# A change to a kernel

A Trainium2 kernel in raw Bass for eight cores. Each change is traced through the code before it is run; then its result is given, and at the end why.

## The inputs

From the reference program:

~~~python
D_MODEL = 2048
BATCH = 1
SEQ = 16384
DEPTH = 1
DEC_BATCH = 4
DEC_SEQ = 2048
PAST_LEN = 128
ATTN_WIDTH = D_MODEL // 2
HEAD_DIM = 64
N_HEADS = ATTN_WIDTH // HEAD_DIM
POOL_WIDTH = D_MODEL - ATTN_WIDTH
POOL_WINDOWS = (2, 4, 8, 16)
N_POOL_GROUPS = len(POOL_WINDOWS)
POOL_GROUP = POOL_WIDTH // N_POOL_GROUPS
DILATED_PATTERNS = ((128, 1), (512, 4), (2048, 16))
D_FF = 4 * D_MODEL
IN_WIDTH = 3 * ATTN_WIDTH + POOL_WIDTH
EPS = 1e-6
NEG = -1e30
kernel_name = "hybrid_dilated_attn_multiscale_pool_encoder"
def setup_inputs(seed: int = 0) -> dict:
    key = jax.random.key(seed)
    ks = jax.random.split(key, 11)
    f32 = jnp.float32
    x_prompt = jax.random.normal(ks[0], (BATCH, SEQ, D_MODEL), f32)
    x_sample = jax.random.normal(ks[1], (DEC_BATCH, DEC_SEQ, D_MODEL), f32)
    ln1_g = 1.0 + 0.02 * jax.random.normal(ks[2], (DEPTH, D_MODEL), f32)
    w_in = jax.random.normal(ks[3], (DEPTH, D_MODEL, IN_WIDTH), f32) * D_MODEL ** -0.5
    pool_w = jax.random.normal(ks[4], (DEPTH, N_POOL_GROUPS, POOL_GROUP, POOL_GROUP), f32) * POOL_GROUP ** -0.5
    pool_scale = 1.0 + 0.1 * jax.random.normal(ks[5], (DEPTH, POOL_WIDTH), f32)
    w_out = jax.random.normal(ks[6], (DEPTH, D_MODEL, D_MODEL), f32) * D_MODEL ** -0.5
    ln2_g = 1.0 + 0.02 * jax.random.normal(ks[7], (DEPTH, D_MODEL), f32)
    w1 = jax.random.normal(ks[8], (DEPTH, D_MODEL, D_FF), f32) * D_MODEL ** -0.5
    w2 = jax.random.normal(ks[9], (DEPTH, D_FF, D_MODEL), f32) * D_FF ** -0.5
    final_g = 1.0 + 0.02 * jax.random.normal(ks[10], (D_MODEL,), f32)
    return {"x_prompt": x_prompt, "x_sample": x_sample, "ln1_g": ln1_g, "w_in": w_in,
            "pool_w": pool_w, "pool_scale": pool_scale, "w_out": w_out, "ln2_g": ln2_g,
            "w1": w1, "w2": w2, "final_g": final_g}
~~~

## The kernel

This version passes the check below. Parts that the changes do not touch are left out, as marked.

~~~python
import contextlib
import numpy as np
import concourse.bass as bass
import concourse.mybir as mybir
from concourse.bass_utils import run_bass_kernel_spmd
F32 = mybir.dt.float32
BF16 = mybir.dt.bfloat16
U8 = mybir.dt.uint8
AF = mybir.ActivationFunctionType
ALU = mybir.AluOpType
D = 2048
DFF = 8192
EPS = 1e-6
NCORES = 8
KB = 1024
# ... lines 16 to 20 left out
NSTEP = 96
NSTEPS = 3 * NSTEP
NPAIR = 24
KINDS = (16, 1, 4)
def step_of(i):
    u, r = divmod(i, NSTEP)
# ... lines 27 to 35 stand in the diff
        done += WEIGHT.get(ev[0], 0)
        while k < len(space) and done * (sum(space) + 1) >= due * total:
            out.append(("AT", first + k))
            k += 1
            due += space[k] if k < len(space) else 0
    assert k == len(space), (first, k)
    return out
def stage_projection():
    evs = [("X", 0, c) for c in range(4)] + [("X", 1, 0), ("X", 1, 1)]
    def keys(s, following):
        for m in range(8):
            evs.extend([("K", s, m, 0), ("K", s, m, 1)])
            if m == 3:
                evs.extend([("S", s), ("R", s)])
            if m % 2 == 1 and following and (s or m in (3, 5)):
                evs.append(("X", s + 1, m // 2 if s else (m + 1) // 2))
    def values(s, following):
        for j in range(4):
            for n in range(2):
                evs.extend([("V", s, j, n, 0), ("V", s, j, n, 1)])
            if following:
                evs.append(("X", s + 1, j))
    def queries(u):
        for m in range(8):
            for half in range(2):
                evs.extend([("Q", u, m, half, 0), ("Q", u, m, half, 1)])
# ... lines 62 to 66 left out
    for s in range(2, 10):
# ... lines 68 to 71 left out
        values(s, own_end)
        if s == 8:
            evs.append(("XH",))
# ... lines 75 to 91 stand in the diff
        for half in range(2):
            a.append(("OP", u, m, half, 0))
            if last:
# ... lines 95 to 100 stand in the diff
        for f in range(32):
            for half in range(2):
                a += [("F1", u, 32 * hf + f, half, 0), ("F1", u, 32 * hf + f, half, 1)]
                if fn and f >= 8 and not hf:
                    a.append(fn.pop(0))
# ... lines 106 to 108 left out
        for m in range(16):
            for half in range(2):
                for p in range(4):
                    a.append(("F2", u, hf, m, half, p))
                    if p == 1 and hf and last:
                        a.append(("SQ2", u) + last)
                last = (m, half)
# ... lines 116 to 139 stand in the diff
    return out, len(p1)
ORDER, P1_LEN = program_order()
SPLIT = {"K": 2, "Q": 2, "V": 2, "U": 2, "OP": 2, "F1": 2, "F2": 4}
ON_ACT = ("V", "S", "R", "SH", "MX", "F1", "S2", "SF")
ON_DVE = ("K", "Q", "UH", "U", "OP", "F2")
def group_of(ev):
    return ev[:-1] if ev[0] in SPLIT else ev
def count_groups():
    no, bk, before, evicted = {}, {}, {}, {}
    turn = {}
    n = {"act": 0, "dve": 0}
    for pos, ev in enumerate(ORDER):
        if ev[0] not in ON_ACT and ev[0] not in ON_DVE:
            continue
        g = group_of(ev)
        if g not in no:
# ... lines 156 to 160 left out
            evicted[g] = (e, n[e])
            turn[bk[g]] = evicted[g]
        if pos < P1_LEN:
            end1 = (len(no), dict(n))
    return no, bk, before, evicted, end1
NO, BANK, BEFORE, EVICTED, END1 = count_groups()
def count_x():
    uses = {}
    for pos, ev in enumerate(ORDER):
        g = group_of(ev)
        if ev[0] in ("OP", "F2", "FN") and g not in uses:
# ... lines 172 to 175 left out
def count_w():
    tiles, first, last = {}, {}, {}
    for pos, ev in enumerate(ORDER):
# ... lines 179 to 190 left out
NWR = 6
# ... lines 192 to 205 left out
    def wait_ge(self, s, v):
        if v > 0 and self.seen.get(s.name, 0) < v:
            self.seen[s.name] = v
            self.e.wait_ge(s, v)
def build_program():
    nc = bass.Bass("TRN2", target_bir_lowering=False)
    def din(name, shape, dt=F32):
        return nc.dram_tensor(name, list(shape), dt, kind="ExternalInput").ap()
# ... lines 214 to 220 left out
    wtab_d = din("wtab", [8, 128, 1536])
    g1_d, g2_d, gf_d = din("g1", [128, 16]), din("g2", [128, 16]), din("gf", [128, 16])
    wq_d, wk_d, wu_d = din("wq", [8, 128, 2048]), din("wk", [8, 128, 2048]), din("wu", [8, 128, 2048])
    wv_d = din("wv", [2, 4, 128, 2048])
# ... lines 225 to 238 left out
    WTB = dsc("WTB", [8, 128, 1536], BF16)
# ... lines 240 to 242 left out
    def view(off, shape, dt):
        n = 1
        for v in shape[1:]:
            n *= v
        nbytes = n * (4 if dt == F32 else 2)
        assert off % 4 == 0 and off + nbytes <= TOP, (off, nbytes)
        ap = arena[:, off:off + nbytes].bitcast(dt)
        if len(shape) == 3:
            ap = ap.rearrange("p (a b) -> p a b", b=shape[2])
        elif len(shape) == 4:
            ap = ap.rearrange("p (a b c) -> p a b c", b=shape[2], c=shape[3])
        return ap
# ... lines 255 to 269 left out
    WQ = view(0, [128, 8, 16, 128], BF16)
# ... lines 271 to 274 left out
    WK = view(64 * KB, [128, 8, 16, 128], BF16)
# ... lines 276 to 281 left out
    WV = view(148 * KB, [128, 2, 16, 512], BF16)
# ... lines 283 to 285 left out
    WU = view(0, [128, 8, 16, 128], BF16)
    hU = [view(32 * KB + 16 * KB * k, [128, 16, 512], BF16) for k in range(3)]
    UTW = 1040
    ut = [view(80 * KB + 4160 * k, [128, UTW], F32) for k in range(2)]
    sa = view(80 * KB + 8320, [128, UTW], F32)
    xh = view(96 * KB, [128, 16, 48], F32)
    sqh = view(99 * KB, [128, 16, 48], F32)
# ... lines 293 to 304 stand in the diff
    tt = [view(130 * KB + 2 * KB * k, [128, 512], F32) for k in range(2)]
    sq = [view(134 * KB + 2 * KB * k, [128, 512], F32) for k in range(2)]
    rl = [view(138 * KB + 2 * KB * k, [128, 512], F32) for k in range(2)]
# ... lines 308 to 318 left out
    pt = [view(o + 2 * KB * k, [128, 1024], BF16) for k in range(NPT)]; o += 2 * KB * NPT
    rc = view(o, [128, 1024], F32); o += 4 * KB
    aost = view(o, [128, 1024], BF16); o += 2 * KB
# ... lines 322 to 328 stand in the diff
    c_wtb = sem("c_wtb")
    wk_ld, wq_ld, wu_ld = sems("wk_ld", 8), sems("wq_ld", 8), sem("wu_ld")
    wv_ld = sems("wv_ld", 2)
    x_ld = sems("x_ld", 2)
    sq_rdy, h_rdy, acc_op = sem("sq_rdy"), sem("h_rdy"), sem("acc_op")
    dn = sem("dn")
# ... lines 335 to 346 left out
    uh_cp, pl_d, pl_p = sem("uh_cp"), sem("pl_d"), sem("pl_p")
    mx_st = sems("mx_st", 2)
# ... lines 349 to 355 left out
    w_ld = sems("w_ld", NWR)
# ... lines 357 to 363 left out
    def evicted(q, g):
        e, n = EVICTED[g]
        q.wait_ge(ev_act if e == "act" else ev_dve, n)
    def end_of_projection(q):
        q.wait_ge(dn, END1[0])
        q.wait_ge(ev_act, END1[1]["act"])
        q.wait_ge(ev_dve, END1[1]["dve"])
    def free_h(s):
        if s in (2, 4):
            return NO["Q", s // 2, 7, 1] + 1
        return NO["V", s, 3, 1] + 1
# ... lines 375 to 389 left out
    for g in NO:
# ... lines 391 to 398 left out
    for g in XUSE:
        if g[0] == "OP" and g[2] > 0:
            nas += 1
            SQNO[g] = len(SQFREE)
            SQFREE.append((0, nas))
        elif g[0] == "F2" and g[2] == 1 and g[3] > 0:
            naf += 1
            SQNO[g] = len(SQFREE)
            SQFREE.append((1, naf))
    def sq_free(q, n):
        if n >= 2:
            which, count = SQFREE[n - 2]
# ... lines 411 to 417 stand in the diff
    def score_ops(i):
        u, hp, st, d, part = step_of(i)
        K, Q = kt[hp % 2], qt[hp % 2]
        Q16 = Q.rearrange("p h (c i) -> p h c i", i=64)
        ops = []
        if d == 1:
            for v in (2 * part, 2 * part + 1):
                S = bank(v % 2).rearrange("p (h c i) -> p h c i", h=2, i=16)
                if v == 0:
                    ops.append((K[:, 960 + 1024:960 + 1152], Q16[:, :, :, 56:64], S[:, :, :, 0:8]))
                    ops.append((K[:, 960:960 + 128], Q16[:, :, :, 0:8], S[:, :, :, 8:16]))
                else:
                    ops.append((K[:, 960 + 128 * v:960 + 128 * v + 128], Q16[:, :, :, 8 * (v - 1):8 * (v + 1)], S))
        elif d == 4:
            c = part
            Qr = Q[:, :, (c % 2) * 512:(c % 2) * 512 + 512].rearrange("p h (r w i) -> p w h r i", w=2, i=64)[:, c // 2]
            def keys(k):
                b = 768 + 512 * k + c
                return K[:, b:b + 509:4]
            S = bank(0).rearrange("p (h r i) -> p h r i", h=2, i=64)
            ops.append((keys(2), Qr[:, :, :, 32:64], S[:, :, :, 0:32]))
            ops.append((keys(0), Qr[:, :, :, 0:32], S[:, :, :, 32:64]))
            ops.append((keys(1), Qr, bank(1).rearrange("p (h r i) -> p h r i", h=2, i=64)))
        else:
            for ci in range(4):
                c = 2 * part + ci % 2 + 8 * (ci // 2)
                q0 = (c % 2) * 512 + (c // 2) * 64
                ops.append((K[:, c:c + 2033:16], Q[:, :, q0:q0 + 64],
                            bank(0)[:, 128 * ci:128 * ci + 128].rearrange("p (h i) -> p h i", h=2)))
            for c2 in range(2):
                c = 2 * part + c2
                two = Q16.rearrange("p h (b a c) i -> p h b a c i", b=2, a=2)[:, :, c2, :, part, :]
                ops.append((K[:, 2048 + c:2048 + c + 1017:8], two,
                            bank(1)[:, 256 * c2:256 * c2 + 256].rearrange("p (h a i) -> p h a i", h=2, a=2)))
        return ops
    def value_ops(i):
# ... lines 454 to 456 left out
        for hl in range(2):
            vc = slice(128 * hl, 128 * hl + 128)
            if d == 1:
                for v in (2 * part, 2 * part + 1):
                    for c2 in range(2):
                        at = 512 * (v % 2) + 256 * hl + 128 * c2
                        pv = P[:, at:at + 128]
# ... lines 464 to 478 left out
            else:
# ... lines 480 to 483 left out
                for c2 in range(2):
                    at = 512 + 256 * c2 + 128 * hl
# ... lines 486 to 489 left out
    def pe_program(e):
        q = Engine(e)
        def products(i):
# ... lines 493 to 502 left out
            for v, p, hl, c2, out in value_ops(i):
                if st == 0 and n:
                    q.wait_ge(o_rdy, 2 * (n - 1) + hl + 1)
                ins = e.matmul(out, lhsT=v, rhs=p, start=(st == 0 and (hl, c2) not in begun), stop=True,
                               skip_group_check=True)
                begun.add((hl, c2))
            ins.then_inc(pv_done, 1)
        def score(i):
# ... lines 511 to 518 left out
            for keys, queries, out in score_ops(i):
                ins = e.matmul(out, lhsT=keys, rhs=queries, start=True, stop=True, skip_group_check=True)
            ins.then_inc(sc_full, 1)
# ... lines 522 to 527 left out
        for ev in ORDER:
# ... lines 529 to 542 left out
            ins = None
            if kind == "K":
                s, m = ev[1:3]
                q.wait_ge(wk_ld[m], 16)
                for kc in range(8 * part, 8 * part + 8):
                    if kc % 4 == 0:
                        q.wait_ge(h_rdy, 4 * s + kc // 4 + 1)
                    ins = e.matmul(out, lhsT=WK[:, m, kc, :], rhs=hh_p[s % 2][:, kc, :],
                                   start=(kc == 0), stop=(kc == 15))
            elif kind == "Q":
                u, m, half = ev[1:4]
                q.wait_ge(wq_ld[m], 16)
                for kc in range(8 * part, 8 * part + 8):
                    ins = e.matmul(out, lhsT=WQ[:, m, kc, :], rhs=hh_p[half][:, kc, :],
                                   start=(kc == 0), stop=(kc == 15))
            elif kind == "V":
                s, j, n = ev[1:4]
                q.wait_ge(wv_ld[n], 64)
                for kc in range(8 * part, 8 * part + 8):
                    ins = e.matmul(out, lhsT=hh_p[s % 2][:, kc, 128 * j:128 * j + 128], rhs=WV[:, n, kc, :],
                                   start=(kc == 0), stop=(kc == 15))
            elif kind == "S":
                q.wait_ge(acc_op, 8 * (ev[1] + 1))
                ins = e.matmul(out, lhsT=ones_f[:], rhs=acc, start=True, stop=True)
            elif kind == "R":
                for j in range(4):
                    ins = e.matmul(out[:, j:j + 1], lhsT=acc[:, 128 * j:128 * j + 128],
                                   rhs=ones_f[:, 0:1], start=True, stop=True)
            elif kind == "SH":
                q.wait_ge(acch_op, 4)
                ins = e.matmul(out[:, 0:48], lhsT=ones_f[:], rhs=acch, start=True, stop=True)
            elif kind == "UH":
# ... lines 575 to 577 left out
                for kc in range(16):
                    ins = e.matmul(out[:, 0:48], lhsT=WU[:, m, kc, :], rhs=hh[:, kc, :],
                                   start=(kc == 0), stop=(kc == 15))
            elif kind == "U":
# ... lines 582 to 584 left out
                for kc in range(8 * part, 8 * part + 8):
                    ins = e.matmul(out, lhsT=WU[:, m, kc, :], rhs=hU[t % 3][:, kc, :],
                                   start=(kc == 0), stop=(kc == 15))
            elif kind == "MX":
                G, dtl, half = ev[1:4]
                q.wait_ge(pw_ld, 16)
                q.wait_ge(pl_p, 2 * G + 2)
                for cc in range(2):
                    ins = e.matmul(out, lhsT=pw[:, G % 4, cc, 128 * dtl:128 * dtl + 128],
                                   rhs=pooled[(2 * G + cc) % 4][:, 512 * half:512 * half + 512],
                                   start=(cc == 0), stop=(cc == 1))
            elif kind == "OP":
                u, m, half = ev[1:4]
                t = WNO["WO", u, m]
                q.wait_ge(w_ld[t % NWR], 16 * (t // NWR + 1))
                order = list(range(8, 16)) + list(range(8))
# ... lines 601 to 607 stand in the diff
                t = WNO["W1", u, f]
                q.wait_ge(w_ld[t % NWR], 16 * (t // NWR + 1))
                for kc in range(8 * part, 8 * part + 8):
# ... lines 611 to 617 stand in the diff
                q.wait_ge(as_op, 30 * (u + 1))
                ins = e.matmul(out, lhsT=ones_f[:], rhs=accs[half], start=True, stop=True)
            elif kind == "F2":
# ... lines 621 to 623 left out
                q.wait_ge(w_ld[t % NWR], 16 * (t // NWR + 1))
                for k in range(8 * part, 8 * part + 8):
                    if m == 0:
                        q.wait_ge(a_rdy, F1NO["F1", u, 32 * hf + k, half] + 1)
                    ins = e.matmul(out, lhsT=wr[t % NWR][:, k % 16, :], rhs=aT(u, k, half),
                                   start=(k == 0), stop=(k == 31))
            elif kind == "SF":
                u, half = ev[1:3]
                q.wait_ge(af_op, 30 * (u + 1))
                ins = e.matmul(out, lhsT=ones_f[:], rhs=accf[half], start=True, stop=True)
            if part == SPLIT.get(kind, 1) - 1:
                ins.then_inc(dn, 1)
    def act_program(e):
# ... lines 637 to 648 left out
        for ev in ORDER:
# ... lines 650 to 653 left out
            if kind == "X":
                n = 4 * ev[1] + ev[2]
                q.wait_ge(x_ld[n % 2], 16 * (n // 2 + 1))
                for k in range(2):
                    t = 2 * n + k
                    if t >= 2:
                        q.wait_ge(acc_op, sums_of(t - 2))
# ... lines 661 to 674 left out
            elif kind == "S":
                q.wait_ge(dn, NO[g] + 1)
                e.activation(out=lnrow, in_=bank(BANK[g]), func=AF.Ln, scale=1.0 / D,
                             bias=epsc[0:128, 0:1]).then_inc(ev_act, 1)
            elif kind == "R":
                s = ev[1]
                q.wait_ge(dn, NO[g] + 1)
                e.activation(out=lnr, in_=bank(BANK[g])[:, 0:4], func=AF.Ln, scale=1.0 / D,
                             bias=epsc[0:128, 0:1]).then_inc(ev_act, 1)
                evicted(q, ("S", s))
                if s >= 2:
                    evicted(q, ("Q", s // 2 - 1, 7, 1) if s - 2 < 6 else ("K", s - 2, 7))
# ... lines 687 to 689 left out
                evicted(q, g)
                e.activation(out=rv[:, 4 * s:4 * s + 4], in_=lnr, func=AF.Exp, scale=-0.5).then_inc(rv_rdy, 1)
            elif kind == "V":
                s, j, n = ev[1:4]
                vt = 4 * s + j
                q.wait_ge(dn, NO[g] + 1)
# ... lines 696 to 701 left out
                e.activation(out=vst[vt % 2][:, 8 * n:8 * n + 8, 0:64],
                             in_=bank(BANK[g]).rearrange("p (a b) -> p a b", b=64), func=AF.Copy,
                             scale=rv[:, vt:vt + 1]).then_inc(ev_act, 1)
            elif kind == "SH":
                q.wait_ge(dn, NO[g] + 1)
                e.activation(out=acch, in_=bank(BANK[g])[:, 0:48], func=AF.Ln, scale=1.0 / D,
                             bias=epsc[0:128, 0:1]).then_inc(ev_act, 1)
                evicted(q, g)
                e.activation(out=rh, in_=acch, func=AF.Exp, scale=-0.5).then_inc(rh_rdy, 1)
            elif kind == "MX":
                G, dtl, half = ev[1:4]
                mo = 2 * G + dtl
                q.wait_ge(dn, NO[g] + 1)
                if half == 0:
                    end_of_projection(q)
                    q.wait_ge(c_ld[3], 16)
                    q.wait_ge(mx_st[mo % 2], 16 * (mo // 2))
                e.activation(out=mxs[mo % 2][:, 512 * half:512 * half + 512], in_=bank(BANK[g]), func=AF.Copy,
                             scale=psc[:, mo % 8:mo % 8 + 1]).then_inc(ev_act, 1)
            elif kind == "SQ1":
# ... lines 722 to 724 left out
                evicted(q, g)
                if m == 0:
                    q.wait_ge(c_ld[1], 16)
                    if u:
                        evicted(q, ("F2", u - 1, 1, 15, 1))
# ... lines 730 to 741 stand in the diff
                u, m, half = ev[1:4]
                g = ("F2", u, 1, m, half)
                x = xk(m, half) if u == 2 else xb[XUSE[g] % NXB]
# ... lines 745 to 753 left out
                    e.dma_start(out=X2D[u, m, half], in_=x).then_inc(xb_st[XUSE[g] % NXB], 16)
            elif kind == "F1":
                n = F1NO[g]
# ... lines 757 to 762 stand in the diff
                buf = accs[half] if kind == "S2" else accf[half]
                q.wait_ge(dn, NO[g] + 1)
                e.activation(out=buf, in_=bank(BANK[g]), func=AF.Ln, scale=1.0 / D,
                             bias=epsc[0:128, 0:1]).then_inc(ev_act, 1)
                evicted(q, g)
# ... lines 768 to 771 left out
    def dve_program(e):
        q = Engine(e)
        adds = 0
# ... lines 775 to 785 left out
        for ev in ORDER:
# ... lines 787 to 790 left out
            if kind == "X":
# ... lines 792 to 794 left out
                if s >= 2:
                    q.wait_ge(dn, free_h(s - 2))
                    if s < 8:
                        q.wait_ge(hb_st[s % 2], 16 * (s // 2))
                for k in range(4):
                    ins = e.tensor_scalar(out=hh_p[s % 2][:, 4 * c + k, :], in0=xc[n % 2][:, k, :],
                                          scalar1=g1[:, 4 * c + k:4 * c + k + 1], scalar2=None, op0=ALU.mult)
                ins.then_inc(h_rdy, 1)
                for k in range(2):
                    t = 2 * n + k
                    q.wait_ge(sq_rdy, t + 1)
                    if t % 8:
                        q.wait_ge(acc_op, sums_of(t) - 1)
                        e.tensor_tensor(out=accw, in0=sqx[0] if t % 8 == 1 else accw, in1=sqx[k],
                                        op=ALU.add).then_inc(acc_op, 1)
                if c == 3:
                    q.wait_ge(acc_op, 8 * s + 7)
                    if s:
                        q.wait_ge(dn, NO["R", s - 1] + 1)
                    e.tensor_tensor(out=acc, in0=accw[:, 0, :], in1=accw[:, 1, :], op=ALU.add).then_inc(acc_op, 1)
            elif kind == "K":
                s, m = ev[1:3]
                q.wait_ge(dn, NO[g] + 1)
# ... lines 818 to 830 left out
            elif kind == "Q":
                u, m, half = ev[1:4]
                n = 8 * u + m
                q.wait_ge(dn, NO[g] + 1)
# ... lines 835 to 851 left out
            elif kind == "V":
# ... lines 853 to 855 left out
                if copies:
                    evicted(q, g)
# ... lines 858 to 867 left out
            elif kind == "XH":
                q.wait_ge(xh_ld, 16)
                for kc in range(16):
                    ins = e.tensor_scalar(out=hh[:, kc, :], in0=xh[:, kc, :], scalar1=g1[:, kc:kc + 1],
                                          scalar2=None, op0=ALU.mult)
                ins.then_inc(hh_rdy, 1)
            elif kind == "UH":
                q.wait_ge(dn, NO[g] + 1)
                q.wait_ge(rh_rdy, 1)
                e.tensor_tensor(out=uh[:, ev[1], :], in0=bank(BANK[g])[:, 0:48], in1=rh,
                                op=ALU.mult).then_inc(ev_dve, 1)
            elif kind == "U":
                u, m, half = ev[1:4]
                n = 8 * u + m
                t = ut[n % 2]
                q.wait_ge(dn, NO[g] + 1)
                q.wait_ge(ru_ld[u % 2], 16 * (u // 2 + 1))
                if half == 0 and n >= 2:
                    q.wait_ge(pl_p, n - 1)
                e.tensor_tensor(out=t[:, 8 + 512 * half:520 + 512 * half], in0=bank(BANK[g]), in1=rrU[u % 2][:, half, :],
                                op=ALU.mult).then_inc(ev_dve, 1)
                if half == 0:
# ... lines 890 to 910 stand in the diff
                        adds += 1
                    q.wait_ge(pl_d, adds)
                    if n >= 4:
                        q.wait_ge(dn, NO["MX", (n - 4) // 2, 1, 1] + 1)
                    e.scalar_tensor_tensor(out=pooled[n % 4], in0=mean, scalar=1.0 / w, in1=t[:, 8:1032],
                                           op0=ALU.mult, op1=ALU.subtract).then_inc(pl_p, 1)
# ... lines 917 to 934 left out
            elif kind == "OP":
                k = XUSE[g]
                q.wait_ge(dn, NO[g] + 1)
                q.wait_ge(xb_ld[k % NXB], 16 * (k // NXB + 1))
                e.tensor_tensor(out=xb[k % NXB], in0=bank(BANK[g]), in1=xb[k % NXB], op=ALU.add).then_inc(ev_dve, 1)
            elif kind == "F2":
                u, hf, m, half = ev[1:5]
                n = F2NO[g]
                q.wait_ge(dn, NO[g] + 1)
# ... lines 944 to 963 left out
    def pool_program(e):
        q = Engine(e)
        tiles = 0
        def weight_tile(t):
            if t >= NWR:
                q.wait_ge(dn, WLAST[t - NWR])
            key = WLIST[t]
            if key[0] == "WO":
                src = wo_d[key[2]]
            elif key[0] == "W1":
                src = w1_d[key[2]]
            else:
                src = w2_d[key[2], key[3], key[4]]
            e.dma_start(out=wr[t % NWR], in_=src.rearrange("p (a b) -> p a b", b=128)).then_inc(w_ld[t % NWR], 16)
        def add_keys(n):
# ... lines 979 to 983 left out
            e.dma_start(out=KT[2 * k:2 * k + 2, :, r:r + 512].rearrange("m p r -> p m r"), in_=kdup[n % 2],
                        accum_op=ALU.add).then_inc(ka_st[n % 2], 16)
        def add_values(vt):
# ... lines 987 to 991 left out
            r = ROW_L3 + 512 * (s - 6) + 128 * j
            e.dma_start(out=VA[r:r + 128, :], in_=vdup[n % 2], accum_op=ALU.add).then_inc(va_st, 16)
        e.memset(ones_f[:], 1.0).then_inc(c_one, 1)
# ... lines 995 to 1000 stand in the diff
            g = group_of(ev)
            whole = kind not in SPLIT or ev[-1] == SPLIT[kind] - 1
            if kind == "X" and ev[1:] == (1, 3):
# ... lines 1004 to 1016 stand in the diff
                    add_values(4 * s - 1)
            elif kind == "V" and ev[3:] == (0, 0):
                s, j = ev[1:3]
# ... lines 1020 to 1024 left out
                if s in (6, 7):
                    m = 4 * (s - 6) + j
                    q.wait_ge(dn, NO["Q", 2, 7, 1] + 1)
                    e.dma_start(out=WU[:, m], in_=wu_d[m].rearrange("p (a b) -> p a b", b=128)).then_inc(wu_ld, 16)
            elif kind == "XH":
                q.wait_ge(sqh_rdy, 1)
                for k, w in enumerate((8, 4, 2, 1)):
                    q.wait_ge(acch_op, k)
                    o = acch.unsqueeze(1) if w == 1 else sqh[:, 0:w, :]
                    e.tensor_tensor(out=o, in0=sqh[:, 0:w, :], in1=sqh[:, w:2 * w, :], op=ALU.add).then_inc(acch_op, 1)
                q.wait_ge(acc_op, 80)
# ... lines 1036 to 1040 left out
            elif kind == "UH" and ev[1] == 7:
                evicted(q, g)
                for t in range(NWR):
                    weight_tile(t)
                tiles = NWR
            elif kind == "SQ1" and ev[2] > 0:
# ... lines 1047 to 1051 left out
                e.tensor_tensor(out=accs[half], in0=accs[half], in1=sq[SQNO[g] % 2], op=ALU.add).then_inc(as_op, 1)
            elif kind == "SQ2" and ev[2] > 0:
# ... lines 1054 to 1057 left out
                e.tensor_tensor(out=accf[half], in0=accf[half], in1=sq[SQNO["F2", u, 1, m, half] % 2],
                                op=ALU.add).then_inc(af_op, 1)
            elif kind == "F1" and whole:
                u, f, half = ev[1:4]
                n = F1NO[g]
                evicted(q, g)
                if f == 0 and half == 0:
                    q.wait_ge(dn, NO["U", 2, 7, 1] + 1)
                if f % 32 == 0 and (u or f):
                    before = ("F2", u, 0, 15, 1) if f else ("F2", u - 1, 1, 15, 1)
                    q.wait_ge(dn, NO[before] + 1)
                if f % 32 == 16:
                    q.wait_ge(dn, NO["OP", u, 15, 1] + 1)
                e.tensor_tensor(out=aT(u, f, half), in0=rl[n % 2], in1=rl[n % 2], op=ALU.mult).then_inc(a_rdy, 1)
            elif kind == "F2" and whole:
                u, hf, m, half = ev[1:5]
                k, n = XUSE[g], F2NO[g]
                evicted(q, g)
                q.wait_ge(xb_ld[k % NXB], 16 * (k // NXB + 1))
                o = xb[k % NXB]
                if u == 2 and hf == 1:
# ... lines 1079 to 1081 left out
                    q.wait_ge(dn, NO["F1", 2, 63, 1] + 1)
                e.tensor_tensor(out=o, in0=xb[k % NXB], in1=tt[n % 2], op=ALU.add).then_inc(xa_rdy, 1)
            while whole and g in NO and tiles >= NWR and tiles < len(WLIST) and WLAST[tiles - NWR] <= NO[g] + 1:
                weight_tile(tiles)
                tiles += 1
    def sp_program(e):
        q = Engine(e)
        def x_chunk(n):
# ... lines 1090 to 1095 stand in the diff
            evicted(q, ("K", s, 7))
            rows = [HOME[SEQ[s] // 2] + 512 * (s % 2)]
            if s in (4, 5):
                rows.append(ROW_R2 + 512 * (s % 2))
# ... lines 1100 to 1106 left out
        def store_values(vt):
            s, j = vt // 4, vt % 4
            evicted(q, ("V", s, j, 1))
# ... lines 1110 to 1119 left out
        def store_queries(n):
            q.wait_ge(ev_dve, EVICTED["Q", n // 8, n % 8, 1][1])
            e.dma_start(out=QT[n // 8, n % 8], in_=qst[n % 4]).then_inc(q_st[n % 4], 16)
        def load_h(t):
            if t >= 3:
                q.wait_ge(dn, NO["U", (t - 3) // 2, 7, (t - 3) % 2] + 1)
            q.wait_ge(hb_st[t % 2], 16 * 3)
            e.dma_start(out=hU[t % 3], in_=HB[t].rearrange("p (a b) -> p a b", b=512)).then_inc(hu_ld[t % 3], 16)
        def load_rows(u):
            if u == 2:
                evicted(q, ("U", 0, 7, 1))
            q.wait_ge(rr_st[0], 16 * 3)
            q.wait_ge(rr_st[1], 16 * 3)
            e.dma_start(out=rrU[u % 2], in_=RRD[2 * u:2 * u + 2].rearrange("a p t -> p a t")).then_inc(ru_ld[u % 2], 16)
        def store_mixed(mo):
            evicted(q, ("MX", mo // 2, mo % 2, 1))
            e.dma_start(out=CAT[mo // 8, 8 + mo % 8], in_=mxs[mo % 2]).then_inc(mx_st[mo % 2], 16)
        def load_pair(n):
            u, hp = divmod(n, 8)
# ... lines 1139 to 1147 left out
            e.dma_start(out=wt[n % 2], in_=WTB[hp]).then_inc(wt_ld[n % 2], 16)
        def load_v1(n, part):
            u, hp = divmod(n, 8)
# ... lines 1151 to 1158 left out
        def load_v4(n, part):
            u, hp = divmod(n, 8)
# ... lines 1161 to 1166 left out
        def load_v16(n, part):
            u, hp = divmod(n, 8)
# ... lines 1169 to 1180 left out
        def store_heads(n):
            q.wait_ge(o_rdy, 2 * n + 2)
            e.dma_start(out=CAT[n // 8, n % 8], in_=aost).then_inc(ao_st, 16)
# ... lines 1184 to 1191 stand in the diff
            else:
# ... lines 1193 to 1199 stand in the diff
                return
            g = XLIST[k]
            if k >= NXB:
# ... lines 1203 to 1211 left out
            if g[0] == "OP":
                u, m, half = g[1:4]
                src = xt_d[2 * u + half][:, m, :]
            elif g[0] == "F2":
# ... lines 1216 to 1218 left out
                src = X1D[u, m, half]
            else:
# ... lines 1221 to 1223 left out
                src = X2D[u, m, half]
            e.dma_start(out=xb[k % NXB], in_=src).then_inc(xb_ld[k % NXB], 16)
# ... lines 1226 to 1244 left out
        values = queries = mixed = heads = 0
        for ev in ORDER:
# ... lines 1247 to 1252 left out
            elif kind == "K" and ev[3] == 0:
# ... lines 1254 to 1256 left out
                elif m == 1:
                    while values < 4 * s:
                        store_values(values)
                        values += 1
                if m == 1:
                    if s < 6:
                        q.wait_ge(h_rdy, 4 * s + 4)
# ... lines 1264 to 1269 left out
            elif kind == "Q" and ev[4] == 0:
# ... lines 1271 to 1275 left out
                while half and queries < 8 * u + m:
                    store_queries(queries)
                    queries += 1
            elif kind == "V" and ev[4] == 1 and ev[3] == 0:
                s, j = ev[1:3]
                if j == 0:
# ... lines 1282 to 1285 left out
                    elif s:
                        while queries < 8 * (s // 2 + 1):
                            store_queries(queries)
                            queries += 1
                while values < 4 * s + j:
                    store_values(values)
                    values += 1
                if s == 9 and j == 1:
# ... lines 1294 to 1299 left out
                    q.wait_ge(h_rdy, 40)
                    q.wait_ge(sq_rdy, 80)
                    load_h(1)
# ... lines 1303 to 1308 stand in the diff
                q.wait_ge(dn, NO["V", 8, 3, 1] + 1)
                e.dma_start(out=xh, in_=xh_d).then_inc(xh_ld, 16)
            elif kind == "SH":
                while values < 40:
# ... lines 1313 to 1315 left out
                e.dma_start(out=edge, in_=edge_d).then_inc(ed_ld, 16)
# ... lines 1317 to 1322 left out
                q.wait_ge(c_wtb, 16)
# ... lines 1324 to 1332 left out
            elif kind == "U" and ev[4] == 1:
# ... lines 1334 to 1341 left out
                    elif half == 0:
                        load_h(5)
            elif kind == "MX" and ev[3] == 1:
# ... lines 1345 to 1353 stand in the diff
                i = ev[1]
                n, st = divmod(i - 2, 12)
                if n >= 0:
                    if st >= 1:
                        p, k = divmod(st - 1, 3)
# ... lines 1359 to 1368 left out
                        load_v4(n, 3)
                    if st == 0 and n and n + 1 < NPAIR:
                        load_pair(n + 1)
# ... lines 1372 to 1381 stand in the diff
                if m == 1:
                    for quarter in (2, 3, 0):
                        load_cat(u + 1, quarter)
                elif m == 13:
                    while heads < 8 * u + 16:
                        store_heads(heads)
                        heads += 1
                    load_cat(u + 1, 1)
# ... lines 1390 to 1419 left out
def _wtab():
# ... lines 1421 to 1423 left out
    for h in range(16):
        hl, out = h % 2, w[h // 2]
        for d, n, col in ((1, 16, 0), (4, 4, 512)):
            wide = 256 // n
            for c in range(n):
                cls = 2 * (c % 8) + c // 8 if n == 16 else c
                j = (n * np.arange(wide // 2) + cls)[None, :].astype(np.float64)
# ... lines 1431 to 1455 left out
def kernel(x_prompt, x_sample, ln1_g, w_in, pool_w, pool_scale, w_out, ln2_g, w1, w2, final_g):
# ... lines 1457 to 1480 left out
    for c in range(NCORES):
# ... lines 1482 to 1497 left out
        edge = np.zeros((128, 12, 16), dtype=np.float32)
# ... lines 1499 to 1506 left out
        in_maps.append(dict(common, xt=xt, xh=xh, vx=vx, mab=mab, edge=edge))
# ... lines 1508 to 1520 left out
~~~

## The check

Each version is built for the chip and then run in the instruction-level simulator with its race detector on. The run must end, and the outputs must be finite and agree with the reference within bounds. A version can fail by a data race, a semaphore race, a deadlock, NaN or inf, wrong values, a read of memory that it has not written, or a refusal by the build. The simulator fills memory that was never written with NaN and refuses most reads of bytes that still belong to an earlier tile.

## Change 1, to the kernel above

~~~diff
--- before.py
+++ after.py
@@ -27,9 +27,9 @@
     hp, st = divmod(r, 12)
     return u, hp, st, KINDS[st % 3], st // 3
 WEIGHT = {"K": 8, "Q": 8, "V": 8, "U": 8, "OP": 8, "F1": 8, "F2": 8, "MX": 2, "UH": 2, "S2": 2, "SF": 2}
-def spread(dense, first, end):
+def spread(dense, first, end, rest):
     total = sum(WEIGHT.get(ev[0], 0) for ev in dense)
-    space = [2 if k % 12 == 2 else 1 for k in range(first, end)]
+    space = [rest if k % 12 == 2 else 1 for k in range(first, end)]
     out, k, done, due = [], 0, 0, 1
     for ev in dense:
         out.append(ev)
@@ -75,17 +75,26 @@
     evs.append(("SH",))
     return evs
 def stage_pooling():
-    evs = [("UH", m) for m in range(8)]
+    evs, pool = [("UH", m) for m in range(8)], []
     for G in range(12):
         u, g = divmod(G, 4)
         tiles = [(0, 0), (1, 0), (0, 1), (1, 1)] if u and not g else [(0, 0), (0, 1), (1, 0), (1, 1)]
         for n, (mm, half) in enumerate(tiles):
-            evs += [("U", u, 2 * g + mm, half, 0), ("U", u, 2 * g + mm, half, 1)]
+            for p in range(2):
+                evs.append(("U", u, 2 * g + mm, half, p))
+                if pool:
+                    evs.append(pool.pop(0))
+            if half:
+                pool += [("PO", 2 * G + mm, lvl) for lvl in range(g + 2)]
             if n == 0 and G >= 2:
                 evs.append(("MX", G - 2, 1, 1))
             elif n and G:
                 evs.append(("MX", G - 1, (n - 1) // 2, (n - 1) % 2))
-    return evs
+            if pool and n:
+                evs.append(pool.pop(0))
+            if len(pool) > 6:
+                evs.append(pool.pop(0))
+    return evs, pool
 def stage_unit(u):
     a, last = [], None
     for m in range(16):
@@ -95,6 +104,8 @@
                 a.append(("SQ1", u) + last)
             a.append(("OP", u, m, half, 1))
             last = (m, half)
+            if u == 0 and m in (2, 3):
+                a.append(("MX", 11, m - 2, half))
     a.append(("SQ1", u) + last)
     fn = [("FN", u - 1, m, half) for m in range(16) for half in range(2)] if u else []
     for hf in range(2):
@@ -116,24 +127,23 @@
         if hf:
             a += [("SQ2", u) + last, ("SF", u, 0), ("SF", u, 1)]
     return a
-PRE = 10
+PRE = 3
 def program_order():
     p1 = stage_projection()
-    pb = stage_pooling()
-    out = p1 + pb[:16] + spread(pb[16:], 0, NSTEP)
+    pb, pool = stage_pooling()
+    out = p1 + pb[:16] + spread(pb[16:], 0, NSTEP, 4)
     at = NSTEP
     for k in range(PRE):
         out.append(("AT", at + k))
         if k == 0:
             out.append(("MX", 10, 1, 1))
-        if k == 5:
-            out += [("MX", 11, dtl, half) for dtl in range(2) for half in range(2)]
+    out += pool
     at += PRE
     for u in range(3):
         d = stage_unit(u)
         end = min((u + 2) * NSTEP + 2, NSTEPS + 2)
         if end > at:
-            out += spread(d[:-50], at, end) + d[-50:]
+            out += spread(d[:-50], at, end, 2) + d[-50:]
             at = end
         else:
             out += d
@@ -293,12 +303,12 @@
     hh = view(102 * KB, [128, 16, 48], BF16)
     acch = view(104 * KB, [128, 48], F32)
     rh = view(104 * KB + 256, [128, 48], F32)
-    edge = view(120 * KB, [128, 12, 16], F32)
-    pooled = [view(122 * KB + 2 * KB * k, [128, 1024], BF16) for k in range(4)]
+    edge = view(95 * KB, [128, 12, 16], F32)
+    pooled = [view((122, 124, 146, 148)[k] * KB, [128, 1024], BF16) for k in range(4)]
     pw = view(130 * KB, [128, 4, 2, 256], BF16)
-    mxs = [view(134 * KB + 2 * KB * k, [128, 1024], BF16) for k in range(2)]
-    rrU = [view(138 * KB + 4 * KB * k, [128, 2, 512], F32) for k in range(2)]
-    uh = view(146 * KB, [128, 8, 48], F32)
+    mxs = [view(138 * KB + 2 * KB * k, [128, 1024], BF16) for k in range(2)]
+    rrU = [view((134, 142)[k] * KB, [128, 2, 512], F32) for k in range(2)]
+    uh = view(93 * KB, [128, 8, 48], F32)
     R = [view(32 * KB * k, [128, 16, 1024], BF16) for k in range(3)]
     wr = [view(96 * KB + 4 * KB * k, [128, 16, 128], BF16) for k in range(NWR)]
     xb = [view(120 * KB + 2 * KB * k, [128, 512], F32) for k in range(NXB)]
@@ -322,7 +332,7 @@
     assert o <= TOP, o
     def xk(m, half):
         n = 2 * m + half
-        base = 32 * KB * ((2 + 1) % 3) if n < 16 else 150 * KB
+        base = 32 * KB * ((2 + 2) % 3) if n < 16 else 150 * KB
         return view(base + 2 * KB * (n % 16), [128, 512], F32)
     c_ld = sems("c_ld", 6)
     c_one = sem("c_one")
@@ -411,7 +421,7 @@
             q.wait_ge(af_op if which else as_op, count)
     def aT(u, f, half):
         f %= 32
-        reg = R[(u + 2) % 3] if f < 16 else R[u % 3]
+        reg = R[u % 3] if f < 16 else R[(u + 1) % 3]
         return reg[:, f % 16, 512 * half:512 * half + 512]
     def acc_bank(hl, c2):
         return bank(2 + 2 * hl + c2)
@@ -601,7 +611,7 @@
                 for k in range(8 * part, 8 * part + 8):
                     kc = order[k]
                     q.wait_ge(cat_ld[kc // 4], 16 * (u + 1))
-                    ins = e.matmul(out, lhsT=wr[t % NWR][:, kc, :], rhs=R[u % 3][:, kc, 512 * half:512 * half + 512],
+                    ins = e.matmul(out, lhsT=wr[t % NWR][:, kc, :], rhs=R[(u + 1) % 3][:, (kc + 8) % 16, 512 * half:512 * half + 512],
                                    start=(k == 0), stop=(k == 15))
             elif kind == "F1":
                 u, f, half = ev[1:4]
@@ -611,7 +621,7 @@
                     if f == 0:
                         q.wait_ge(h2_rdy, OPNO["OP", u, kc, half] + 1)
                     ins = e.matmul(out, lhsT=wr[t % NWR][:, kc, :],
-                                   rhs=R[(u + 1) % 3][:, kc, 512 * half:512 * half + 512],
+                                   rhs=R[(u + 2) % 3][:, kc, 512 * half:512 * half + 512],
                                    start=(kc == 0), stop=(kc == 15))
             elif kind == "S2":
                 u, half = ev[1:3]
@@ -730,12 +740,11 @@
                     e.activation(out=accs[half], in_=x, func=AF.Square).then_inc(s2_rdy, 1)
                 else:
                     n = SQNO[g]
-                    if n < 2:
-                        q.wait_ge(mx_st[0], 16 * 12)
-                        q.wait_ge(mx_st[1], 16 * 12)
                     sq_free(q, n)
                     e.activation(out=sq[n % 2], in_=x, func=AF.Square).then_inc(s2_rdy, 1)
-                e.activation(out=R[(u + 1) % 3][:, m, 512 * half:512 * half + 512], in_=x, func=AF.Copy,
+                if u == 0 and m == 8:
+                    q.wait_ge(pl_p, 24)
+                e.activation(out=R[(u + 2) % 3][:, m, 512 * half:512 * half + 512], in_=x, func=AF.Copy,
                              scale=g2[:, m:m + 1]).then_inc(h2_rdy, 1)
                 e.dma_start(out=X1D[u, m, half], in_=x).then_inc(xb_st[XUSE[g] % NXB], 16)
             elif kind == "SQ2":
@@ -757,6 +766,9 @@
                 q.wait_ge(dn, NO[g] + 1)
                 if n >= 2:
                     q.wait_ge(a_rdy, n - 1)
+                else:
+                    q.wait_ge(mx_st[0], 16 * 12)
+                    q.wait_ge(mx_st[1], 16 * 12)
                 e.activation(out=rl[n % 2], in_=bank(BANK[g]), func=AF.Relu).then_inc(ev_act, 1)
             elif kind in ("S2", "SF"):
                 u, half = ev[1:3]
@@ -890,21 +902,24 @@
                     evicted(q, ("UH", m))
                     e.tensor_copy(out=t[:, 0:8], in_=uh[:, m, 16 * u:16 * u + 8]).then_inc(uh_cp, 1)
                     e.tensor_copy(out=t[:, 1032:1040], in_=uh[:, m, 16 * u + 8:16 * u + 16]).then_inc(uh_cp, 1)
+            elif kind == "PO":
+                n, lvl = ev[1:3]
+                u, m = divmod(n, 8)
+                t, G, w = ut[n % 2], n // 2, 2 << (m // 2)
+                if lvl == 0:
+                    q.wait_ge(uh_cp, 2 * n + 2)
+                    evicted(q, ("U", u, m, 1))
+                    q.wait_ge(pl_p, n)
                 else:
-                    G, w = n // 2, 2 << (m // 2)
-                    q.wait_ge(uh_cp, 2 * n + 2)
-                    evicted(q, g)
-                    q.wait_ge(pl_p, n)
-                    for lvl in range(m // 2 + 1):
-                        src = sa if lvl else t
-                        wide = UTW + 1 - (2 << lvl)
-                        if lvl:
-                            q.wait_ge(pl_d, adds)
-                        e.tensor_tensor(out=sa[:, 0:wide], in0=src[:, 0:wide], in1=src[:, 1 << lvl:wide + (1 << lvl)],
-                                        op=ALU.add).then_inc(pl_d, 1)
-                        adds += 1
+                    q.wait_ge(pl_d, adds)
+                if lvl <= m // 2:
+                    src = sa if lvl else t
+                    wide = UTW + 1 - (2 << lvl)
+                    e.tensor_tensor(out=sa[:, 0:wide], in0=src[:, 0:wide], in1=src[:, 1 << lvl:wide + (1 << lvl)],
+                                    op=ALU.add).then_inc(pl_d, 1)
+                    adds += 1
+                else:
                     q.wait_ge(ed_ld, 16)
-                    q.wait_ge(pl_d, adds)
                     mean = sa[:, 8 - w // 2:1032 - w // 2]
                     for k, cols in enumerate((mean[:, 0:8], mean[:, 1016:1024])):
                         e.tensor_tensor(out=cols, in0=cols, in1=edge[:, G, 8 * k:8 * k + 8], op=ALU.mult).then_inc(pl_d, 1)
@@ -995,6 +1010,8 @@
         e.memset(ones_b[:], 1.0).then_inc(c_one, 1)
         e.memset(epsc[:], EPS).then_inc(c_one, 1)
         for m in range(8):
+            if m == 2:
+                q.wait_ge(h_rdy, 3)
             e.dma_start(out=WK[:, m], in_=wk_d[m].rearrange("p (a b) -> p a b", b=128)).then_inc(wk_ld[m], 16)
         for ev in ORDER:
             kind = ev[0]
@@ -1004,13 +1021,16 @@
                 q.wait_ge(h_rdy, 8)
                 for m in range(8):
                     e.dma_start(out=WQ[:, m], in_=wq_d[m].rearrange("p (a b) -> p a b", b=128)).then_inc(wq_ld[m], 16)
-                for n in range(2):
-                    for ch in range(4):
-                        e.dma_start(out=WV[:, n, 4 * ch:4 * ch + 4, :],
-                                    in_=wv_d[n, ch].rearrange("p (a b) -> p a b", b=512)).then_inc(wv_ld[n], 16)
-                e.dma_start(out=WTB, in_=wtab_d).then_inc(c_wtb, 16)
+            elif kind == "Q" and ev[1] == 0 and ev[3:] == (0, 0):
+                m = ev[2]
+                n, ch = divmod(m, 4)
+                q.wait_ge(dn, NO["K", 1, 7] + 1 + 2 * m)
+                e.dma_start(out=WV[:, n, 4 * ch:4 * ch + 4, :],
+                            in_=wv_d[n, ch].rearrange("p (a b) -> p a b", b=512)).then_inc(wv_ld[n], 16)
             elif kind == "K" and ev[3] == 0:
                 s, m = ev[1:3]
+                if s == 2 and m == 0:
+                    e.dma_start(out=WTB, in_=wtab_d).then_inc(c_wtb, 16)
                 if s in (6, 7) and m >= 5:
                     add_keys(4 * (s - 4) + m - 5)
                 if s in (7, 8) and m == 1:
@@ -1090,6 +1110,8 @@
             if n >= 2:
                 q.wait_ge(h_rdy, n - 1)
                 q.wait_ge(sq_rdy, 2 * (n - 1))
+            if n == 4:
+                q.wait_ge(wk_ld[4], 16)
             c = n % 4
             e.dma_start(out=xc[n % 2], in_=xt_d[n // 4][:, 4 * c:4 * c + 4, :]).then_inc(x_ld[n % 2], 16)
         def store_keys(s):
@@ -1184,8 +1206,10 @@
         def load_cat(u, quarter):
             if u:
                 q.wait_ge(dn, NO["F1", u - 1, 63, 1] + 1)
+            elif quarter < 2:
+                q.wait_ge(dn, NO["U", 2, 7, 0] + 1)
             else:
-                q.wait_ge(dn, NO["U", 2, 7, 1] + 1)
+                q.wait_ge(dn, NO["U", 1, 7, 0] + 1)
             if quarter < 2:
                 n = 8 * u + 4 * quarter + 3
                 q.wait_ge(ao_st, 16 * (n + 1))
@@ -1193,7 +1217,7 @@
                 for k in range(2):
                     q.wait_ge(mx_st[k], 16 * (4 * u + 2 * (quarter - 1)))
             c = 4 * quarter
-            e.dma_start(out=R[u % 3][:, c:c + 4, :],
+            e.dma_start(out=R[(u + 1) % 3][:, (c + 8) % 16:(c + 8) % 16 + 4, :],
                         in_=CAT[u, c:c + 4].rearrange("m p t -> p m t")).then_inc(cat_ld[quarter], 16)
         def load_x(k):
             if k >= len(XLIST):
@@ -1303,6 +1327,7 @@
                     q.wait_ge(dn, NO["K", 9, 7] + 1)
                     load_h(2)
                     evicted(q, ("K", 9, 7))
+                    q.wait_ge(acc_op, 80)
                     load_rows(0)
                     load_rows(1)
             elif kind == "XH":
@@ -1345,9 +1370,8 @@
                 while mixed < 2 * ev[1] + ev[2] + 1:
                     store_mixed(mixed)
                     mixed += 1
-                if mixed == 24:
-                    q.wait_ge(pl_p, 24)
-                    q.wait_ge(dn, NO["MX", 11, 1, 1] + 1)
+                if mixed == 22:
+                    q.wait_ge(dn, NO["MX", 10, 1, 1] + 1)
                     for k in range(3):
                         load_x(k)
             elif kind == "AT":
@@ -1372,10 +1396,12 @@
                     if st == 2 and heads < n:
                         store_heads(heads)
                         heads += 1
-                if i == NSTEP + 3:
-                    for quarter in (2, 3, 0):
-                        load_cat(0, quarter)
-                if i == NSTEP + 5:
+                if i == NSTEP - 12:
+                    load_cat(0, 2)
+                    load_cat(0, 3)
+                if i == NSTEP + 1:
+                    load_cat(0, 0)
+                if i == NSTEP + 2:
                     load_cat(0, 1)
             elif kind == "F2" and ev[5] == 0 and ev[2] == 1 and ev[1] < 2 and ev[4] == 0:
                 u, m = ev[1], ev[3]
~~~

### Trace

1. The hunks in order.
- `spread` takes `rest`, the due-weight of every twelfth attention step.
- `stage_pooling` adds events `("PO", n, lvl)` from a list `pool`, and returns its remainder.
- `stage_unit` moves the four MX 11 events into unit 0's OP stream.
- `PRE` goes from 10 to 3; `program_order` emits the remaining `pool` after the PRE steps.
- Views: `edge` at 95 KB, `pooled` at 122/124/146/148 KB, `mxs` at 138, `rrU` at 134/142, `uh` at 93. `xk` and the `R` roles rotate by one.
- ACT: the `mx_st` waits move from SQ1 to F1, and a `pl_p` 24 wait is added at unit 0, m 8.
- DVE: the pooling arithmetic leaves the `U` half-1 branch for a `PO` branch, using `uh_cp`, `pl_p`, `pl_d`, `sa`, `ut`.
- Pool queue: WK loads from m 2 wait on `h_rdy` 3; WV loads are paced by Q; the WTB load is moved.
- SP: `x_chunk(4)` waits on `wk_ld[4]`; `load_cat` has new waits and an R rotation; `load_rows` waits on `acc_op` 80; `load_x` starts at `mixed == 22`; the `load_cat` triggers are earlier.

2. `spread` appends every dense event in order and inserts AT events between them. It therefore does not alter the relative order of U, PO and MX. An event missing from WEIGHT counts 0, so PO adds no weight. The final `assert k == len(space)` relies on `done` reaching `total`, where the left side is total*(sum+1). The last `due` before k ends is at most 1 + sum. The assertion holds.

3. The PO level count. For group g, `range(g + 2)` gives g+1 adds and one final level. On DVE `m // 2` equals g, so levels 0..g add and level g+1 takes the else branch. That branch still ends with `.then_inc(pl_p, 1)`. One increment of `pl_p` per n is kept, after the last level.

4. The block that moved had been inside the U event, so every pooling finished in DVE program order before the next U. The remaining wait is in U: `if half == 0 and n >= 2: q.wait_ge(pl_p, n - 1)`. It protects `ut[n % 2]` against the pooling of n-2. Question: is the last PO of n-2 always placed before U of n, half 0? Both run on DVE, and the Trainium skill states that the DVE queue is strict FIFO, so a wait there on a later DVE increment cannot be met.

5. The list by hand. Each U part appends the U event first and then pops one PO; after a tile with n ≥ 1 one more is popped. Sizes:
- G=0 (2 levels): tile 1 pushes 2, pops to 1; tile 2 empties it; tile 3 pushes 2, pops to 1.
- G=1 (3 levels): tile 0 empties; tile 1 pushes 3, pops to 2; tile 2 empties; tile 3 pushes 3, pops to 2.
- G=2 (4 levels): tile 0 empties; tile 1 pushes 4, pops to 3; tile 2 pops three to 0; tile 3 pushes 4, pops to 3.
- G=3 (5 levels): tile 0 pops two to 1; tile 1 p=0 empties; push 5 for n=6, pop to 4; tile 2 pops two and one to 1; tile 3 p=0 empties; push 5 for n=7, pop (7,0), leaving (7,1)..(7,4).

Through G=3 the order is (0,0),(0,1),(1,0),(1,1), and each n-2 is empty in time: for n=7 (tile 2 of G=3), PO of n=5 does not exist in the list after G=3 tile 1.

6. That last count for n=5: its four levels were pushed at G=2 tile 3, one popped there, two at G=3 tile 0, one at tile 1 p=0. So (5,3) precedes U(0,7,0). It closes.

7. G=4 is u=1, g=0, with tiles `[(0, 0), (1, 0), (0, 1), (1, 1)]`.
- Tile 0, U(1,0,0): n=8, needs `pl_p` 7, given by PO(6,4), which came at G=3 tile 3 p=0. Pops: (7,1) after part 0, (7,2) after part 1. For n==0 of the loop no extra pop is made (`if pool and n`), and `len(pool) > 6` is false.
- Tile 1, U(1,1,0): event part 0, then (7,3); event part 1, then (7,4).

The DVE number is n = 8*1+1 = 9, so the wait is `pl_p` ≥ 8. Poolings 0..6 give 7; the eighth increment is the `scalar_tensor_tensor` of PO(7,4), which stands after both parts of U(1,1,0).

8. Could the wait be dropped by the cache in `wait_ge`? The largest earlier DVE wait on `pl_p` is 7 (PO(7,0) waits n=7, U n=8 waits 7). `seen` is below 8, so the instruction is emitted. Could the U branch run later than its part 1? The DVE loop's first lines (787 to 790) are left out. The loop walks ORDER, and at either part of U(1,1,0) the PO(7,4) event is still ahead. Could another engine raise `pl_p`? The printed code increments it only in this branch.

Finding: DVE waits at U(1,1,0) for an increment issued further down its own queue. The wait is also a real need, since n=9 overwrites `ut[1]`, which PO(7,4) still reads through `in1=t[:, 8:1032]`. After DVE stops, the U bank is never evicted and PE, ACT, SP and Pool come to rest on it. The same pattern stands at G=8.

9. The projection changes come earlier in time. WK m 2 waits for `h_rdy` 3, which needs x chunks 0..2; these need no WK. `x_chunk(4)` waits for `wk_ld[4]`, which follows from those. No cycle. WV chunk m waits for K 1 plus 2m groups, so at Q m the earlier Q groups suffice, two per m; V comes after. That closes.

10. Views. `sa` ends at 81920+8320+4160 = 94400 bytes, below `uh` at 95232. `uh` is 1536 bytes and ends at 96768, below `edge` at 97280, which is 768 bytes and ends at 98048, below `xh` at 98304. `rrU[0]` 134–138, `mxs` 138–142, `rrU[1]` 142–146 and `pooled` 146–150 KB do not meet. The `rrU` load now waits on `acc_op` 80; the projection buffers' places there are left out.

11. `load_x` at `mixed == 22` writes 120–126 KB over `pooled[0]` and `pooled[1]`. Poolings 22 and 23 use slots 2 and 3, and the wait on `NO["MX", 10, 1, 1] + 1` covers the last reads of slots 0 and 1. It closes. The `R` rotation is consistent across `load_cat`, OP, F1 and SQ1, with `(kc + 8) % 16` on both sides.

12. Weighing. The self-wait at U(1,1,0) depends on no timing: the order is fixed by `stage_pooling` and DVE runs in order. Nothing in the printed projection code offers an earlier certain fault; a race over left-out buffers there stays only possible. The forecast is that the run stops with DVE waiting for `pl_p` to reach 8 while it stands at 7.

Verdict before the run: it deadlocks (chance of passing: 4 in 100).

### Result

The version deadlocked.

~~~text
DeadlockException: Deadlock detected!
simulate(): machine quiescent with 5 timeline(s) still parked — deadlock:
  Core 0: DVE waits for an instruction of its own.
  Core 0: DVE is stuck at I-29636 (EventSemaphore, just before kernel.py:899): pl_p (Sem173) is 7 and must be >= 8. DVE I-29646 (TensorScalarPtr, kernel.py:930) would add 1, but comes 10 instructions after this wait, on the same engine; 16 more instructions would add to it.
  Core 0: PE is stuck at I-4671 (EventSemaphore, just before kernel.py:603): pl_p (Sem173) is 7 and must be >= 8. DVE I-29646 (TensorScalarPtr, kernel.py:930) would add 1, but comes 10 instructions after I-29636, where DVE is stuck; 16 more instructions would add to it.
  Core 0: PL is stuck at I-31718 (EventSemaphore, just before kernel.py:992): dn (Sem132) is 267 and must be >= 331. PE I-4673 (Matmult, kernel.py:603) would add 1, but comes 2 instructions after I-4671, where PE is stuck; 749 more instructions would add to it.
  Core 0: ACT is stuck at I-25326 (EventSemaphore, just before kernel.py:729): dn (Sem132) is 267 and must be >= 268. PE I-4673 (Matmult, kernel.py:603) would add 1, but comes 2 instructions after I-4671, where PE is stuck; 749 more instructions would add to it.
  Core 0: SP is stuck at I-34916 (EventSemaphore, just before kernel.py:1177): pv_done (Sem195) is 28 and must be >= 29. PE I-4693 (Matmult, kernel.py:516) would add 1, but comes 22 instructions after I-4671, where PE is stuck; 259 more instructions would add to it.
~~~

## Trying a fix

Step 8 found it: `pl_p` is 7, U(1,1,0) needs 8, and PO(7,4) follows on DVE. Levels up to n-2 must precede half 0. SP slips likewise: `load_cat(0, 1)` at step 98 needs eight `ao_st` stores; head 7's store stands at step 100.

~~~diff
--- before.py
+++ after.py
@@ -81,4 +81,6 @@
         tiles = [(0, 0), (1, 0), (0, 1), (1, 1)] if u and not g else [(0, 0), (0, 1), (1, 0), (1, 1)]
         for n, (mm, half) in enumerate(tiles):
+            while not half and pool and pool[0][1] < 2 * G + mm - 1:
+                evs.append(pool.pop(0))
             for p in range(2):
                 evs.append(("U", u, 2 * g + mm, half, p))
@@ -1403,4 +1405,7 @@
                     load_cat(0, 0)
                 if i == NSTEP + 2:
+                    while heads < 8:
+                        store_heads(heads)
+                        heads += 1
                     load_cat(0, 1)
             elif kind == "F2" and ev[5] == 0 and ev[2] == 1 and ev[1] < 2 and ev[4] == 0:
~~~

The flush places (7,3), (7,4), and likewise (15,3), (15,4), before the tiles that need them; other groups keep their order. Storing head 7 at step 98 needs `o_rdy` 16, which PE also needs before step 96's products, so it should arrive. The risks are the unseen attention buffers beside `pooled` at 146 to 150 KB, and `load_cat` waiting on U(1,7,0) although `hU[0]` is read by U(1,7,1); later `pv_done` waits likely cover that. Chance of passing: 66 in 100.

The patched version passed the check.

The run confirms that both patched orders build, end without a race report and agree with the reference; it was not run on a chip. The patch cures the fault. It gives up letting two levels each of poolings 7 and 15 trail the next tile's products, and SP waits for head 7 two attention steps sooner. Neither hunk was tested alone. The printed `NO["U", 1, 7, 0] + 1` in `load_cat` stayed as it was, and the guess that later `pv_done` waits cover it rests on left-out lines.

## Why change 1 failed

The deciding rule comes from a skill page: the VectorE queue is strict FIFO, so `q.wait_ge(pl_p, n - 1)` can be met only by poolings issued ahead of it. Before the change, pooling sat inside U's half-1 branch, ahead of any later U.

The second fault follows the same rule on SP, whose program issues `store_heads` and `load_cat` in order: a load that waits for eight stores has to follow the eighth. With `PRE` at 10, the load at `NSTEP + 5` came after that store.

A chip would hang too, since the wait sits in an in-order queue.

The trace in hindsight. Step 7 decided it, resting on the pop count of step 5; both recount correctly, and the message confirms 7 against 8. One side remark is false: the finding under step 8 lets PE, ACT, SP and Pool come to rest on the U bank that is never evicted, while the message shows PE waiting for `pl_p` 8 itself, ACT and PL for PE's `dn`, and SP for PE's `pv_done`. Left unseen is the second deadlock, on SP, which no run showed because the first fault stops the program earlier. At `i == NSTEP + 2`, `divmod(96, 12)` gives n=8, st=0, and only seven stores (112 of the 128 that `ao_st` has to reach) precede `load_cat(0, 1)` in the printed lines. Step 11 checked only slots and `R` there. The patched version stores heads up to 8 first. Step 10 names the left-out projection buffers, and step 8 the left-out DVE loop lines; the result confirms step 8's reading.

To carry over. When a block is moved out of an event into a deferred queue of events, walk the new order for each wait that stays behind on the same in-order engine, and check that its increment is issued earlier; do the same for triggers that are moved ahead of stores on their own queue.
